# A change to a kernel

A Trainium2 kernel in Tile. Each change is traced through the code before it is run; then its result is given, and at the end why.

## The inputs

From the reference program:

~~~python
D_MODEL = 1024
BATCH = 1
SEQ = 512
DEPTH = 1
D_MIX = 1024
GDN_HEADS = 4
GDN_HEAD_DIM = 128
GDN_WIDTH = 512
GDN_CONV = 4
GDN_CHUNK = 64
DSA_HEADS = 4
DSA_HEAD_DIM = 64
DSA_WIDTH = 256
DSA_Q_RANK = 256
DSA_KV_RANK = 128
IDX_HEADS = 4
IDX_DIM = 64
DSA_TOPK_MAX = 256
Q_BLOCK = 128
CONV_CH = 256
CONV_WIDTH = 31
MEM_LEN = 256
XA_HEADS = 4
XA_HEAD_DIM = 128
XA_WIDTH = 512
D_FF = 4 * D_MODEL
EPS = 1e-6
IN_SPLITS = (3 * GDN_WIDTH, GDN_WIDTH, GDN_HEADS, GDN_HEADS,
             DSA_Q_RANK, DSA_KV_RANK, IDX_DIM, IDX_HEADS, 2 * CONV_CH)
N_IN = 3 * GDN_WIDTH + GDN_WIDTH + 2 * GDN_HEADS + DSA_Q_RANK + DSA_KV_RANK + IDX_DIM + IDX_HEADS + 2 * CONV_CH
CHUNK = 64
CONV_WIDTH_2 = D_MODEL
CONV_GROUPS = 16
CONV_K = 3
LRU_WIDTH = D_MODEL
LRU_HEADS = 16
LRU_HEAD_DIM = LRU_WIDTH // LRU_HEADS
LRU_CONV_K = 4
LRU_C = 8.0
D_FF_2 = ((-(-8 * D_MODEL // 3)) + 255) // 256 * 256
RMS_EPS = 1e-6
IN_TOTAL = sum(IN_WIDTHS)
_drawn_inputs = setup_inputs
def setup_inputs(seed=0):
    out = dict(first_inputs(seed))
    for name, value in second_inputs(seed + 1).items():
        if name != "x":
            out[name + "_2"] = value
    return out
def setup_inputs(seed=0):
    import zlib
    import numpy as np
    out = dict(_drawn_inputs(seed))
    spreads = {}
    factors = {'norm_mix': 2.742,
     'gdn_norm': 5.854,
     'dsa_q_norm': 8.0,
     'dsa_k_norm': 8.0,
     'conv_dw_b': 3.782,
     'conv_ln_g': 7.198,
     'conv_ln_b': 6.812,
     'norm_mem': 8.0,
     'norm_cross': 8.0,
     'xa_q_norm': 8.0,
     'xa_k_norm': 8.0,
     'norm_mlp': 2.82,
     'ln1_g_2': 3.825,
     'conv_b_b_2': 12.574,
     'lru_ba_2': 64.0,
     'lru_bx_2': 49.001,
     'gate_bias_2': 8.0,
     'ln2_g_2': 21.993}
    for name, (base, spread) in spreads.items():
        noise = np.random.default_rng([zlib.crc32(name.encode()), seed]).standard_normal(out[name].shape)
        drawn = base * np.exp(spread * noise) if base else spread * noise
        out[name] = __import__('jax').numpy.asarray(drawn.astype(out[name].dtype))
    for name, factor in factors.items():
        out[name] = (out[name] * factor).astype(out[name].dtype)
    return out
~~~

## The kernel

This version passes the check below. Parts that the changes do not touch are left out, as marked.

~~~python
import numpy as np
import concourse.bass as bass
import concourse.tile as tile
from concourse import mybir
F32 = mybir.dt.float32
F32R = mybir.dt.float32r
I32 = mybir.dt.int32
AF = mybir.ActivationFunctionType
ALU = mybir.AluOpType
AX = mybir.AxisListType
P = 128
T = 512
NB = T // P
KD = 8
M = 256
EPS = 1e-6
H = 4
NEG = -1.0e30
LOW = -1.0e38
GONE = -3.0e38
VEC = {}
_nv = 0
for _n, _w in (("norm_mix", 8), ("norm_mem", 8), ("norm_cross", 8), ("norm_mlp", 8), ("ln1", 8), ("ln2", 8),
               ("final", 8), ("gconv", 48), ("gnorm", 1), ("alog", 4), ("dtb", 4), ("dqn", 1), ("dkn", 1),
               ("cdw", 62), ("cdb", 2), ("clg", 2), ("clb", 2), ("xqn", 1), ("xkn", 1), ("ca", 24), ("cb", 32),
               ("cbb", 8), ("lba", 8), ("lbx", 8), ("lam", 8), ("gba", 8), ("gbb", 8)):
    VEC[_n] = (_nv, _w)
    _nv += _w
NVEC = _nv
C_ID, C_ONE, C_UP, C_GM, C_CB, C_CS, C_SEL = 0, 128, 256, 384, 512, 640, 768
C_HALF = 896
NCST = 898
FF2 = 2816
NSLOT = 77
NMM, NGT = 3, 5
def consts():
    c = np.zeros((P, NCST), np.float32)
    i = np.arange(P)
    c[:, C_ID:C_ID + P] = np.eye(P)
    c[:, C_ONE:C_ONE + P] = 1.0
    up = i[:, None] <= i[None, :]
    c[:, C_UP:C_UP + P] = up
    c[:, C_GM:C_GM + P] = np.where(up, -NEG, NEG)
    low = i[None, :] <= i[:, None]
    c[:, C_CB:C_CB + P] = np.where(low, 0.0, NEG)
    c[:, C_CS:C_CS + P] = np.where(low, 3.0e38, LOW)
    c[:64, C_HALF] = 1.0
    c[64:, C_HALF + 1] = 1.0
    c[:64, C_SEL:C_SEL + 64] = np.eye(64)
    c[:64, C_SEL + 64:C_SEL + 128] = np.eye(64)
    m = np.zeros((P, 8, P), np.int32)
    for l in range(7):
        b = i >> l
        m[:, l] = (b[:, None] % 2 == 1) & (b[None, :] == b[:, None] - 1)
    m[:, 7] = m[:, 0].T
    return c, m
def pack_w(w, cols):
    k, n = w.shape
    return np.ascontiguousarray(w.reshape(k // P, P, n // cols, cols // P, P).transpose(2, 1, 3, 0, 4)) \
        .reshape(n // cols, P, -1)
def pack_k(w, cols):
    k, n = w.shape
    return np.ascontiguousarray(w.reshape(k // P, P, n // cols, cols).transpose(2, 1, 0, 3)).reshape(n // cols, P, -1)
def lay_out(inp):
    g = {k: np.asarray(v) for k, v in inp.items()}
    f = np.float32
    a = {}
    def act(x):
        return np.ascontiguousarray(x.T.reshape(KD, P, -1).transpose(1, 0, 2))
    a["x"] = act(g["x"][0])
    a["mem"] = act(g["mem"][0])
# ... lines 72 to 89 left out
    w = g["w_in_2"][0]
    b_a, c_a, x_a, x_b, g_b, ga, gb = [w[:, i * 1024:(i + 1) * 1024] for i in range(7)]
    cx = np.concatenate([c_a.reshape(1024, 8, 1, P), x_a.reshape(1024, 8, 1, P)], axis=2).reshape(1024, 2048)
    a["w_in2"] = pack_w(np.concatenate([x_b, g_b, gb, cx, b_a, ga], axis=1), 256)
    for n in ("w_out_a_2", "w_out_b_2", "w_o_2"):
        a[n] = pack_w(g[n][0], 256)
# ... lines 96 to 108 left out
    def put(name, arr):
        o, n = VEC[name]
        v[:, o:o + n] = arr
# ... lines 112 to 121 left out
    put("cdw", g["conv_dw"][0].reshape(31, 2, P).transpose(2, 1, 0).reshape(P, 62))
    put("ca", g["conv_a_w_2"][0].reshape(3, 8, P).transpose(2, 1, 0).reshape(P, 24))
    put("cb", g["conv_b_w_2"][0].reshape(4, 8, P).transpose(2, 1, 0).reshape(P, 32))
    put("alog", np.broadcast_to(g["gdn_a_log"][0], (P, 4)))
# ... lines 126 to 129 left out
    a["cst"], a["msk"] = consts()
    return a
class Net:
    def __init__(self, nc, tc, aps):
        self.nc, self.tc, self.a = nc, tc, aps
        self.n = 0
    def t(self, pool, tag, shape=(P, T), dt=F32, bufs=None):
        self.n += 1
        kw = {} if bufs is None else {"bufs": bufs}
        return pool.tile(list(shape), dt, name=f"{tag}_{self.n}", tag=tag, **kw)
    def slot(self, tag, w=T, dt=F32):
        self.n += 1
        return self.slots.tile([P, T], dt, name=f"{tag}_{self.n}", tag="slot", bufs=NSLOT)[:, :w]
    def ps(self, tag="gt"):
        self.n += 1
        return self.psum.tile([P, T], F32, name=f"{tag}_{self.n}", tag=tag, bufs={"mm": NMM, "gt": NGT}[tag])
    def sm(self, tag, n, bufs=2):
        return self.t(self.small, tag, (P, n), F32, bufs)
    def vec(self, name, j=0, n=1):
        o = VEC[name][0] + j
        return self.vecs[:, o:o + n]
    def cst_(self, off, n=P):
        return self.cst[:, off:off + n]
    def split(self, src, scale=None, tag="hl", w=T):
        nc = self.nc
        hi, lo = self.slot(tag + "h", w, F32R), self.slot(tag + "l", w, F32R)
        if scale is None:
            nc.scalar.copy(hi, src)
            nc.vector.tensor_sub(lo, src, hi.bitcast(F32))
        else:
            nc.scalar.mul(hi, src, scale)
            nc.vector.scalar_tensor_tensor(lo, src, scale, hi.bitcast(F32), op0=ALU.mult, op1=ALU.subtract)
        return hi, lo
    def weight(self, src, size):
        nc = self.nc
        st = self.t(self.wp, "ws", (P, 2048), bufs=2)[:, :size]
        nc.sync.dma_start(st, src)
        r = []
        cut = -(-size // (2 * P)) * P
        for j in range(2):
            s = st[:, j * cut:min(size, (j + 1) * cut)]
            hi = self.t(self.wp, "wh", (P, 1024), F32R, bufs=2)[:, :s.shape[1]]
            lo = self.t(self.wp, "wl", (P, 1024), F32R, bufs=2)[:, :s.shape[1]]
            nc.scalar.copy(hi, s)
            nc.vector.tensor_sub(lo, s, hi.bitcast(F32))
            r.append((hi, lo))
        return r
    def mm3(self, ps, wh, wl, xh, xl, start, stop):
        mm = self.nc.tensor.matmul
        mm(ps, wh, xh, start=start, stop=False)
        mm(ps, wh, xl, start=False, stop=False)
        mm(ps, wl, xh, start=False, stop=stop)
    def linear(self, src, kt, cols, xs, evac, order=None):
        nt = cols // P
        order = order or range(kt)
        for c in range(src.shape[0]):
            w = self.weight(src[c], kt * cols)
            for j in range(nt):
                ps = self.ps("mm")
                for n, k in enumerate(order):
                    g, o = divmod((j * kt + k) * P, -(-kt * cols // (2 * P)) * P)
                    wh, wl = w[g]
                    s = slice(o, o + P)
                    self.mm3(ps, wh[:, s], wl[:, s], xs[k][0], xs[k][1], n == 0, n == kt - 1)
                evac(c * nt + j, ps)
    def rsqrt(self, x, scale, eps, w):
        nc = self.nc
        t = self.sm("rs_t", 32, 3)[:, :w]
        y = self.sm("rs_y", 32, 6)[:, :w]
        b = self.sm("rs_b", 32, 3)[:, :w]
        nc.vector.tensor_scalar(t, x, scale, eps, op0=ALU.mult, op1=ALU.add)
        nc.vector.tensor_scalar(y.bitcast(I32), t.bitcast(I32), -0.5, float(0x5f3759df), op0=ALU.mult, op1=ALU.add)
        nc.vector.tensor_scalar(t, t, -0.5, None, op0=ALU.mult)
        for _ in range(3):
            nc.vector.tensor_mul(b, y, y)
            nc.vector.tensor_mul(b, b, t)
            nc.vector.scalar_tensor_tensor(y, b, 1.5, y, op0=ALU.add, op1=ALU.mult)
        return y
    def bcast(self, cols, ps):
        for b, c in enumerate(cols):
            self.nc.tensor.matmul(ps[:, b * P:(b + 1) * P], c.to_broadcast([P, P]), self.cst_(C_ID),
                                  start=True, stop=True)
    def tokens(self, sq, ps, nb=NB):
        for b in range(nb):
            self.nc.tensor.matmul(ps[:, b:b + 1], sq[:, b * P:(b + 1) * P], self.cst_(C_ONE, 1),
                                  start=True, stop=True)
    def flip(self, ps, x, nb=NB):
        for b in range(nb):
            s = slice(b * P, (b + 1) * P)
            self.nc.tensor.transpose(ps[:, s], x[:, s], self.cst_(C_ID))
    def row_sums(self, ps, nb, out):
        for b in range(nb):
            s = self.t(self.small, "rsq", (P, P), F32, 2)
            self.nc.scalar.activation(s, ps[:, b * P:(b + 1) * P], AF.Square, accum_out=out[:, b:b + 1])
    def rms_start(self):
        self.acc = None
    def rms_add(self, x, w=T, eng=None):
        nc = self.nc
        s = self.slot("sq", w)
        nc.scalar.activation(s, x, AF.Square)
        if self.acc is None:
            self.acc = s
        else:
            (eng or nc.gpsimd).tensor_add(s, self.acc, s)
            self.acc = s
    def rms(self, n=T):
        ps = self.ps()
        self.tokens(self.acc, ps, n // P)
        return self.rsqrt(ps[:, :n // P], 1.0 / 1024, EPS, n // P)
    def rms_bc(self, n=T):
        y = self.rms(n)
        ps = self.ps()
        self.bcast([y[:, b:b + 1] for b in range(n // P)], ps)
        r = self.slot("rstd", n)
        self.nc.scalar.copy(r, ps[:, :n])
        return y, r
    def finish(self, i, gain):
        if i == 0:
            self.rms_start()
            self.xg = [None] * KD
        if gain is not None:
            self.xg[i] = self.split(self.x[i], self.vec(gain, i), tag="xg")
        self.rms_add(self.x[i], eng=self.nc.vector if i == KD - 1 else None)
    def build(self, out):
        tc = self.tc
        with tc.tile_pool(name="cpool", bufs=1) as self.cp, tc.tile_pool(name="wpool", bufs=2) as self.wp, \
                tc.tile_pool(name="slots", bufs=1) as self.slots, tc.tile_pool(name="small", bufs=2) as self.small, \
                tc.tile_pool(name="psum", bufs=1, space=bass.MemoryType.PSUM) as self.psum:
            self.first()
            self.second(out)
    def load_x(self):
        x = []
        for k in range(KD):
            t = self.slot("x")
            self.nc.scalar.dma_start(t, self.a["x"][:, k, :])
            x.append(t)
        return x
    def first(self):
        nc, tc = self.nc, self.tc
# ... lines 269 to 280 left out
        for k in range(KD):
            self.rms_add(x[k], eng=nc.vector)
        _, rstd = self.rms_bc()
        xn = []
        for k in range(KD):
            n = self.slot("xn")
            nc.vector.scalar_tensor_tensor(n, x[k], self.vec("norm_mix", k), rstd, op0=ALU.mult, op1=ALU.mult)
            xn.append(self.split(n, tag="xn"))
        y = self.mix(xn)
        with tc.issue_after(self.late.ins):
            self.x = self.load_x()
        def add_x(i, ps):
            nc.vector.tensor_add(self.x[i], ps, self.x[i])
            self.finish(i, "norm_cross")
        self.linear(self.a["w_out"], KD, 256, y, add_x, order=(6, 7, 4, 5, 0, 1, 2, 3))
        self.cross()
        self.mlp()
    def memory(self, mem):
        nc = self.nc
        mm = nc.tensor.matmul
        mg = []
        self.rms_start()
        for k in range(KD):
            if k % 2 == 0:
                hi, lo = self.slot("mgh", T, F32R), self.slot("mgl", T, F32R)
            s = slice(k % 2 * M, k % 2 * M + M)
            g = self.vec("norm_mem", k)
            nc.scalar.mul(hi[:, s], mem[k], g)
            nc.vector.scalar_tensor_tensor(lo[:, s], mem[k], g, hi[:, s].bitcast(F32), op0=ALU.mult, op1=ALU.subtract)
            mg.append((hi[:, s], lo[:, s]))
        for k in range(KD):
            self.rms_add(mem[k], M)
        rm = self.t(self.cp, "rm", (P, 2), F32, 1)
        nc.vector.tensor_copy(rm, self.rms(M))
        gg = self.t(self.cp, "xgg", (P, 1), F32, 1)
        nc.vector.tensor_mul(gg, self.vec("xqn"), self.vec("xkn"))
        raw = [self.slot(f"kr{j}") for j in range(2)]
        self.vx = [self.slot(f"vx{j}") for j in range(2)]
        ss = self.t(self.cp, "kss", (P, 8), F32, 1)
        def proj(src, evac):
            for c in range(2):
                w = self.weight(src[c], KD * 256)
                for j in range(2):
                    ps = self.ps("mm")
                    s = slice(j * P, (j + 1) * P)
                    for k in range(KD):
                        wh, wl = w[k // 4]
                        cs = slice(k % 4 * 256, (k % 4 + 1) * 256)
                        mm(ps[:, :M], mg[k][0][:, s], wh[:, cs], start=k == 0, stop=False)
                        mm(ps[:, :M], mg[k][0][:, s], wl[:, cs], start=False, stop=False)
                        mm(ps[:, :M], mg[k][1][:, s], wh[:, cs], start=False, stop=k == KD - 1)
                    evac(c, j, ps)
        def k_evac(c, j, ps):
            nc.scalar.mul(raw[j][:, c * 256:(c + 1) * 256], ps[:, :256], rm[:, j:j + 1])
            self.row_sums(raw[j][:, c * 256:(c + 1) * 256], 2, ss[:, j * 4 + 2 * c:j * 4 + 2 * c + 2])
        def v_evac(c, j, ps):
            nc.scalar.mul(self.vx[j][:, c * 256:(c + 1) * 256], ps[:, :256], rm[:, j:j + 1])
        proj(self.a["wk"], k_evac)
        proj(self.a["wv"], v_evac)
        r = self.rsqrt(ss, 1.0 / P, EPS, 8)
        for j in range(2):
            for h in range(H):
                s = slice(h * P, (h + 1) * P)
                nc.vector.tensor_scalar(raw[j][:, s], raw[j][:, s], r[:, j * 4 + h:j * 4 + h + 1], None, op0=ALU.mult)
        self.kx = [self.slot(f"kx{i}") for i in range(2)]
        for h in range(H):
            ps = self.ps()
            for j in range(2):
                nc.tensor.transpose(ps[:, j * P:(j + 1) * P], raw[j][:, h * P:(h + 1) * P], self.cst_(C_ID))
            nc.scalar.mul(self.kx[h // 2][:, h % 2 * M:h % 2 * M + M], ps[:, :M], gg)
    def mix(self, xn):
        nc, tc = self.nc, self.tc
        with tc.tile_pool(name="gdn", bufs=1) as self.gp:
            y = [None] * 8
            self.msk = self.t(self.gp, "msk", (P, 8, P), I32, 1)
            nc.scalar.dma_start(self.msk, self.a["msk"])
            idn = self.cst_(C_ID)[:, None, :].to_broadcast([P, NB, P])
            self.B = []
            for l in range(8):
                self.B.append(self.slot("B"))
                nc.gpsimd.tensor_copy(self.B[l].rearrange("p (b i) -> p b i", b=NB), idn)
            self.cq = []
            th = []
            qkv = {}
            self.cpad = []
            def evac(i, ps):
                if i == 0:
                    self.kab = self.slot("kab")
                    nc.scalar.copy(self.kab, ps)
                    self.gates()
                elif i < 4:
                    c = self.slot("cq")
                    nc.scalar.copy(c, ps)
                    self.cq.append(c)
                    if i == 3:
                        self.dsa_proj()
                        self.dsa_scores()
                elif 8 <= i < 10:
                    t = self.slot("th")
                    nc.scalar.activation(t, ps, AF.Tanh, scale=0.5)
                    th.append(t)
                elif 10 <= i < 12:
                    j = i - 10
                    pad = self.t(self.gp, f"cpad{j}", (P, T + 30), F32, 1)
                    nc.gpsimd.memset(pad[:, 0:30], 0.0)
                    nc.vector.scalar_tensor_tensor(pad[:, 30:], th[j], 1.0, ps, op0=ALU.add, op1=ALU.mult)
                    self.cpad.append(pad)
                    if j == 1:
                        self.conv_taps(0)
                else:
                    h, s = divmod(i - 4 if i < 8 else i - 8, 4)
                    if s < 3:
                        qkv[h, s] = self.gdn_conv(h, s, ps)
                        if s == 2:
                            qkv[h] = self.gdn_solve(h, qkv[h, 0], qkv[h, 1], qkv[h, 2])
                    else:
                        z = self.slot("z")
                        self.late = nc.scalar.activation(z, ps, AF.Silu)
                        y[h] = self.gdn_scan(h, z, qkv[h])
                        if h < 3:
                            self.dsa_select(h + 1)
                        if h == 1:
                            self.conv_taps(1)
                        if h == 2:
                            y[6], y[7] = self.conv_norm()
            self.linear(self.a["w_in"], KD, 256, xn, evac)
            y[4], y[5] = self.dsa_attend()
            return [self.split(t, tag="y") for t in y]
    def gates(self):
        nc = self.nc
        ps = self.ps()
# ... lines 412 to 414 left out
        tk = ps[:, :256].rearrange("p (b c) -> p b c", b=NB)
        sp = lambda tag, n=16: self.t(self.gp, tag, (P, n), F32, 1)
        ab = sp("ab", 48)
        abv = ab.rearrange("p (b c) -> p b c", b=NB)
# ... lines 419 to 433 left out
        nc.scalar.activation(v3(eb), abv[:, :, 4:8], AF.Exp, scale=-1.0)
        l = self.log1p(e, 16, self.gp)
        nc.vector.tensor_scalar(a, a, 0.0, None, op0=ALU.max)
        nc.vector.tensor_add(a, a, l)
# ... lines 438 to 454 left out
        nc.scalar.activation(self.el, ps2[:, 16:32], AF.Exp)
    def log1p(self, e, n, pool):
        nc = self.nc
        w, d, l, z = (self.t(pool, f"l1_{c}", (P, n), F32, 1) for c in "wdlz")
# ... lines 459 to 469 left out
    def taps(self, out, pad, w, k, bias):
        nc = self.nc
        nc.vector.tensor_scalar(out, pad[:, 0:T], w[:, 0:1], bias, op0=ALU.mult, op1=ALU.add)
        for j in range(1, k):
            nc.vector.scalar_tensor_tensor(out, pad[:, j:j + T], w[:, j:j + 1], out, op0=ALU.mult, op1=ALU.add)
    def short_conv(self, out, x, w, k, bias=0.0):
        nc = self.nc
        nc.scalar.activation(out, x, AF.Identity, scale=w[:, k - 1:k], bias=bias)
        for d in range(1, k):
            nc.vector.scalar_tensor_tensor(out[:, d:], x[:, :T - d], w[:, k - 1 - d:k - d], out[:, d:],
                                           op0=ALU.mult, op1=ALU.add)
    def gdn_conv(self, h, s, ps):
        c = self.slot("qkv")
        self.short_conv(c, ps, self.vec("gconv", (s * 4 + h) * 4, 4), 4)
        self.nc.scalar.activation(c, c, AF.Silu)
        return c
    def gdn_solve(self, h, q, k, v):
        nc = self.nc
        mm = nc.tensor.matmul
# ... lines 489 to 505 left out
        kbe, kdc, vb = self.slot("kbe"), self.slot("kdc"), self.slot("vb")
# ... lines 507 to 516 left out
        gam, qe = self.slot("gam"), self.slot("qe")
# ... lines 518 to 521 left out
        nc.scalar.activation(qe, db, AF.Exp)
        nc.vector.tensor_mul(qe, qe, q)
        kq = self.ps()
        for b in range(NB):
            mm(kq[:, sl[b]], k[:, sl[b]], q[:, sl[b]], start=True, stop=True)
        kk = self.ps()
        for b in range(NB):
            mm(kk[:, sl[b]], k[:, sl[b]], k[:, sl[b]], start=True, stop=True)
        qk = self.slot("qk")
        for b in range(NB):
            nc.vector.scalar_tensor_tensor(qk[:, sl[b]], kq[:, sl[b]], rk[:, b:b + 1], gam[:, sl[b]],
                                           op0=ALU.mult, op1=ALU.mult)
        cb = self.ps()
        self.bcast([c1[:, b:b + 1] for b in range(NB)], cb)
        nc.vector.tensor_mul(gam, gam, cb)
        at = self.slot("at")
        for b in range(NB):
            nc.vector.scalar_tensor_tensor(at[:, sl[b]], kk[:, sl[b]], rk[:, b:b + 1], gam[:, sl[b]],
                                           op0=ALU.mult, op1=ALU.mult)
        v4 = lambda t: t.rearrange("p (b i) -> p b i", b=NB)
        mk = lambda l: self.msk[:, l:l + 1, :].to_broadcast([P, NB, P])
        E, D = self.B[7], None
        nc.vector.copy_predicated(v4(E), mk(7), v4(at))
        for l in range(7):
            pp = self.ps()
            for b in range(NB):
                mm(pp[:, sl[b]], at[:, sl[b]], self.cst_(C_ID) if l == 0 else D[:, sl[b]], start=True, stop=True)
            B = self.B[l]
            nc.vector.copy_predicated(v4(B), mk(l), v4(pp))
            if l == 0:
                D = B
                continue
            if l < 6:
# ... lines 555 to 557 left out
                D = self.slot("D")
# ... lines 559 to 562 left out
            E = self.slot("E")
            nc.vector.tensor_copy(E, pe)
        pw = self.ps()
        for b in range(NB):
            mm(pw[:, sl[b]], kbe[:, sl[b]], E[:, sl[b]], start=True, stop=True)
        wt = self.slot("wt")
        nc.scalar.copy(wt, pw)
        return rq, qe, qk, kdc, vb, E, wt
    def gdn_scan(self, h, z, parts):
        nc = self.nc
        mm = nc.tensor.matmul
        rq, qe, qk, kdc, vb, E, wt = parts
        col = lambda t, b: t[:, b * 4 + h:b * 4 + h + 1]
        u, o = self.ps(), self.ps()
        vn, sums = self.slot("vn"), self.sm("oss", 4)
        S = None
        for b in range(NB):
            s = slice(b * P, (b + 1) * P)
            mm(u[:, s], E[:, s], vb[:, s], start=True, stop=b == 0)
            if b:
                mm(u[:, s], wt[:, s], S, start=False, stop=True)
            nc.vector.tensor_copy(vn[:, s], u[:, s])
            if b < NB - 1:
                ps = self.ps()
                mm(ps[:, 0:P], kdc[:, s], vn[:, s], start=True, stop=True)
            if b:
                mm(o[:, s], qe[:, s], S, start=True, stop=False)
            mm(o[:, s], qk[:, s], vn[:, s], start=b == 0, stop=True)
            if b < NB - 1:
                S2 = self.t(self.gp, "S", (P, P), F32, 4)
                if b:
                    nc.vector.scalar_tensor_tensor(S2, S, col(self.el, b), ps[:, 0:P], op0=ALU.mult, op1=ALU.add)
                else:
                    nc.vector.tensor_copy(S2, ps[:, 0:P])
                S = S2
# ... lines 598 to 602 left out
        nc.vector.tensor_mul(r, r, rq)
        on = self.slot("on")
        for b in range(NB):
            s = slice(b * P, (b + 1) * P)
            nc.scalar.mul(on[:, s], o[:, s], r[:, b:b + 1])
        ps = self.ps()
        self.flip(ps, on)
        y = self.slot("y")
        nc.vector.scalar_tensor_tensor(y, ps, self.vec("gnorm"), z, op0=ALU.mult, op1=ALU.mult)
        return y
    def conv_taps(self, j):
        nc = self.nc
        if j == 0:
            self.hw = self.t(self.gp, "cdwh", (P, 62), F32, 1)
            nc.vector.tensor_scalar(self.hw, self.vec("cdw", 0, 62), 0.5, None, op0=ALU.mult)
            self.cvo = []
        o = self.slot("cvo")
        self.taps(o, self.cpad[j], self.hw[:, 31 * j:31 * j + 31], 31, self.vec("cdb", j))
        self.cvo.append(o)
    def conv_norm(self):
        nc = self.nc
        y = [self.slot("y") for _ in range(2)]
        for e in range(2):
            ps = self.ps()
            for b in range(2):
                for j in range(2):
                    t = (2 * e + b) * P
                    nc.tensor.transpose(ps[:, (2 * b + j) * P:(2 * b + j + 1) * P], self.cvo[j][:, t:t + P],
                                        self.cst_(C_ID))
            n = self.slot("cn")
            for b in range(2):
                st, mv = self.sm("bst", 6), self.sm("bmv", 2)
                c = slice(2 * b * P, 2 * (b + 1) * P)
                nc.vector.bn_stats(st, ps[:, c])
                nc.vector.bn_aggr(mv, st)
                r = self.rsqrt(mv[:, 1:2], 1.0, EPS, 1)
                nc.vector.tensor_scalar(n[:, c], ps[:, c], mv[:, 0:1], r, op0=ALU.subtract, op1=ALU.mult)
            pt = self.ps()
            for j in range(2):
                for b in range(2):
                    nc.tensor.transpose(pt[:, (2 * j + b) * P:(2 * j + b + 1) * P],
                                        n[:, (2 * b + j) * P:(2 * b + j + 1) * P], self.cst_(C_ID))
            for j in range(2):
                nc.scalar.activation(y[j][:, 2 * e * P:2 * (e + 1) * P], pt[:, 2 * j * P:2 * (j + 1) * P], AF.Silu,
                                     scale=self.vec("clg", j), bias=self.vec("clb", j))
        return y
    def dsa_proj(self):
        nc = self.nc
        W = {}
        for n, w in (("w_qb", 512), ("w_qi", 512), ("w_kvb", 192)):
# ... lines 653 to 655 left out
        mm = nc.tensor.matmul
        self.qd, self.qi = [], []
        ss = self.t(self.gp, "dss", (P, 20), F32, 1)
        for n, dst in (("w_qi", self.qi), ("w_qb", self.qd)):
            for j in range(2):
                ps = self.ps("mm")
# ... lines 662 to 666 left out
        ps = self.ps("mm")
        mm(ps, self.cst[0:64, C_SEL:C_SEL + P], self.kab[0:64, :], start=True, stop=True)
        self.ki = self.slot("kidx")
        nc.scalar.copy(self.ki, ps)
        self.kdn = self.slot("kdn")
        pk = self.ps("mm")
        mm(pk, W["w_kvb"][:, 0:P], ckv, start=True, stop=True)
        nc.scalar.copy(self.kdn, pk)
        sq = [self.slot("dsq") for _ in range(3)]
        for j in range(2):
            nc.scalar.activation(sq[j], self.qd[j], AF.Square)
        nc.scalar.activation(sq[2], self.kdn, AF.Square)
        pt = self.ps()
        for b in range(NB):
            t = slice(b * P, (b + 1) * P)
            for j in range(2):
                c = b * 4 + 2 * j
                mm(pt[:, c:c + 2], sq[j][:, t], self.cst_(C_HALF, 2), start=True, stop=True)
            mm(pt[:, 16 + b:17 + b], sq[2][:, t], self.cst_(C_HALF, 1), start=True, stop=True)
        r = self.rsqrt(pt[:, 0:20], 1.0 / 64, EPS, 20)
        self.rqd = self.t(self.gp, "rqd", (P, 16), F32, 1)
        nc.vector.tensor_scalar(self.rqd, r[:, 0:16], 0.125, None, op0=ALU.mult)
        bc = self.ps()
        self.bcast([r[:, 16 + b:17 + b] for b in range(NB)], bc)
        gg = self.t(self.gp, "dgg", (P, 1), F32, 1)
        nc.vector.tensor_mul(gg, self.vec("dqn"), self.vec("dkn"))
        nc.vector.scalar_tensor_tensor(self.kdn, self.kdn, gg, bc, op0=ALU.mult, op1=ALU.mult)
        pv = self.ps()
        for b in range(NB):
            mm(pv[:, b * 64:(b + 1) * 64], ckv[:, b * P:(b + 1) * P], W["w_kvb"][:, P:P + 64],
               start=True, stop=True)
        self.vd = self.slot("vd", 256)
        nc.scalar.copy(self.vd, pv[:, 0:256])
    def dsa_scores(self):
        nc = self.nc
        self.bias = {}
        for b in range(1, NB):
            n = (b + 1) * P
            t = slice(b * P, (b + 1) * P)
            sc = self.slot("sc", n)
            for h in range(H):
                e = slice(64 * (h % 2), 64 * (h % 2) + 64)
                ps = self.ps()
                nc.tensor.matmul(ps[:, :n], self.qi[h // 2][e, t], self.ki[e, 0:n], start=True, stop=True)
                r = self.slot("rl", n)
                nc.scalar.activation(r, ps[:, :n], AF.Relu)
                w = self.widx[:, b * 4 + h:b * 4 + h + 1]
                if h == 0:
                    nc.vector.tensor_scalar(sc, r, w, None, op0=ALU.mult)
                else:
                    nc.vector.scalar_tensor_tensor(sc, r, w, sc, op0=ALU.mult, op1=ALU.add)
            nc.vector.tensor_tensor(sc[:, b * P:], sc[:, b * P:], self.cst_(C_CS), op=ALU.min)
            self.bias[b] = sc
    def dsa_select(self, b):
        nc = self.nc
        sc = self.bias[b]
        for _ in range(16):
            m8 = self.sm("m8", 8, 3)
            nc.vector.max(m8, sc)
            nc.vector.match_replace(sc, m8, sc, GONE)
        nc.vector.tensor_scalar(sc, sc, -2.0e38, NEG, op0=ALU.is_gt, op1=ALU.mult)
    def dsa_attend(self):
        nc = self.nc
        mm = nc.tensor.matmul
        yt = [self.slot("y") for _ in range(2)]
        for b in range(NB):
            n = (b + 1) * P
            t = slice(b * P, (b + 1) * P)
            po = self.ps()
            for h in range(H):
                e = slice(64 * (h % 2), 64 * (h % 2) + 64)
                c = b * 4 + h
                ps = self.ps()
                mm(ps[:, :n], self.qd[h // 2][e, t], self.kdn[e, 0:n], start=True, stop=True)
                lg = self.slot("lg", n)
                mx, nb, sm = self.sm("mx", 1, 6), self.sm("nb", 1, 6), self.sm("sm", 1, 6)
                bias = self.cst_(C_CB) if b == 0 else self.bias[b]
                nc.vector.tensor_tensor_reduce(lg, ps[:, :n], bias, 1.0, GONE, ALU.add, ALU.max, mx)
                nc.vector.scalar_tensor_tensor(nb, mx, -1.0, self.rqd[:, c:c + 1], op0=ALU.mult, op1=ALU.mult)
                nc.scalar.activation(lg, lg, AF.Exp, bias=nb, scale=self.rqd[:, c:c + 1], accum_out=sm)
                nc.vector.reciprocal(sm, sm)
                nc.vector.tensor_scalar(lg, lg, sm, None, op0=ALU.mult)
                pt = self.ps()
                self.flip(pt, lg, b + 1)
                pr = self.slot("pr", n)
                nc.scalar.copy(pr, pt[:, :n])
                for j in range(b + 1):
                    mm(po[e, (h // 2) * P:(h // 2 + 1) * P], self.vd[:, j * 64:(j + 1) * 64],
                       pr[:, j * P:(j + 1) * P], start=j == 0, stop=j == b)
            for j in range(2):
                nc.scalar.copy(yt[j][:, t], po[:, j * P:(j + 1) * P])
        return yt
    def cross(self):
        nc = self.nc
        mm = nc.tensor.matmul
        rs = self.sm("rsx", 4)
        nc.vector.tensor_copy(rs, self.rms())
        rs2 = self.sm("rsx2", 4)
        nc.vector.tensor_mul(rs2, rs, rs)
        qx, fx = [], []
        def q_evac(i, ps):
            q = self.slot("qx")
            nc.scalar.copy(q, ps)
            pt = self.ps()
            self.flip(pt, q)
            f, o = self.sm("gf", 4), self.sm("fx", 4, 4)
            self.row_sums(pt, NB, f)
            nc.vector.tensor_mul(f, rs2, f)
            r = self.rsqrt(f, 1.0 / P, EPS, 4)
            nc.vector.scalar_tensor_tensor(o, r, P ** -0.5, rs, op0=ALU.mult, op1=ALU.mult)
            qx.append(q)
            fx.append(o)
        self.linear(self.a["wq"], KD, 256, self.xg, q_evac)
        yx = []
        for h in range(H):
            kx = self.kx[h // 2][:, h % 2 * M:h % 2 * M + M]
            pr = [self.slot("px") for _ in range(2)]
            for b in range(NB):
                ps = self.ps()
                mm(ps[:, :M], qx[h][:, b * P:(b + 1) * P], kx, start=True, stop=True)
                mx, nb, sm = self.sm("mx", 1, 6), self.sm("nb", 1, 6), self.sm("sm", 1, 6)
                nc.vector.reduce_max(mx, ps[:, :M], axis=AX.X)
                nc.vector.scalar_tensor_tensor(nb, mx, -1.0, fx[h][:, b:b + 1], op0=ALU.mult, op1=ALU.mult)
                lg = self.slot("lg", M)
                nc.scalar.activation(lg, ps[:, :M], AF.Exp, bias=nb, scale=fx[h][:, b:b + 1], accum_out=sm)
                nc.vector.reciprocal(sm, sm)
                nc.vector.tensor_scalar(lg, lg, sm, None, op0=ALU.mult)
                pt = self.ps()
                self.flip(pt, lg, 2)
                for j in range(2):
                    (nc.scalar.copy if j else nc.vector.tensor_copy)(pr[j][:, b * P:(b + 1) * P],
                                                                     pt[:, j * P:(j + 1) * P])
            po = self.ps()
            for j in range(2):
                mm(po, self.vx[j][:, h * P:(h + 1) * P], pr[j], start=j == 0, stop=j == 1)
            yx.append(self.split(po, tag="yx"))
        def add_x(i, ps):
            nc.vector.tensor_add(self.x[i], ps, self.x[i])
            self.finish(i, "norm_mlp")
        self.linear(self.a["wo"], 4, 512, yx, add_x)
    def mlp(self):
        nc = self.nc
        _, rstd = self.rms_bc()
        nc.vector.tensor_mul(rstd, rstd, rstd)
        xg = self.xg
        for part in range(4):
            hid = []
            def up(i, ps):
                r = self.slot("tmp")
                self.late = nc.scalar.activation(r, ps, AF.Relu)
                nc.vector.tensor_mul(r, r, r)
                hid.append(self.split(r, tag="hid"))
            def down(i, ps):
                d = self.slot("tmp")
                nc.vector.tensor_mul(d, ps, rstd)
                (nc.vector if part == 3 else nc.gpsimd).tensor_add(self.x[i], self.x[i], d)
                if part == 3:
                    self.finish(i, "ln1")
            self.linear(self.a["w1"][4 * part:4 * part + 4], KD, 256, xg, up)
            self.linear(self.a["w2"][4 * part:4 * part + 4], 8, 256, hid, down)
    def second(self, out):
        nc, tc = self.nc, self.tc
        xg = self.xg
        _, rstd = self.rms_bc()
        with tc.tile_pool(name="b2", bufs=1) as bp:
            c4 = self.t(bp, "c4", (P, 8), F32, 1)
            c4n = self.t(bp, "c4n", (P, 8), F32, 1)
            hb = self.t(bp, "hb", (P, 16), F32, 1)
            nm = self.t(bp, "nlam", (P, 8), F32, 1)
            em = self.t(bp, "elam", (P, 8), F32, 1)
            lam = self.vec("lam", 0, 8)
            nc.vector.tensor_scalar(nm, lam, -1.0, None, op0=ALU.mult)
            nc.vector.tensor_tensor(em, nm, lam, op=ALU.max)
            nc.scalar.activation(em, em, AF.Exp, scale=-1.0)
            l = self.log1p(em, 8, bp)
            nc.vector.tensor_scalar(nm, nm, 0.0, None, op0=ALU.max)
            nc.vector.tensor_add(l, l, nm)
            nc.vector.tensor_scalar(c4, l, -4.0, None, op0=ALU.mult)
            nc.vector.tensor_scalar(c4n, l, 4.0, None, op0=ALU.mult)
            nc.vector.tensor_scalar(hb, self.vec("lba", 0, 16), 0.5, None, op0=ALU.mult)
            hgb = self.t(bp, "hgb", (P, 16), F32, 1)
            nc.vector.tensor_scalar(hgb, self.vec("gba", 0, 16), 0.5, None, op0=ALU.mult)
            LW = {}
            for n in ("lwa", "lwx"):
                for e in range(2):
                    LW[n, e] = self.slot(n)
                    with tc.issue_after(self.late.ins):
                        nc.scalar.dma_start(LW[n, e], self.a[n][:, 4 * e:4 * e + 4, :].rearrange("p j c -> p (j c)"))
            hs, ya, yb, mg = [None] * 8, [None] * 8, [None] * 8, [None] * 8
            hold, gates = {}, {}
            last = {}
            def lru(j, ps):
                x = self.slot("xb")
                nc.vector.tensor_mul(x, ps, rstd)
                u = self.slot("lu")
                self.short_conv(u, x, self.vec("cb", 4 * j, 4), 4, bias=self.vec("cbb", j))
                pr, pi = self.ps(), self.ps()
                nc.tensor.matmul(pr, LW["lwa", j // 4][:, j % 4 * P:(j % 4 + 1) * P], u, start=True, stop=True)
                nc.tensor.matmul(pi, LW["lwx", j // 4][:, j % 4 * P:(j % 4 + 1) * P], u, start=True, stop=True)
                tr, ti = self.slot("tr"), self.slot("ti")
                nc.scalar.activation(tr, pr, AF.Tanh, scale=0.5, bias=hb[:, j:j + 1])
                nc.scalar.activation(ti, pi, AF.Tanh, scale=0.5, bias=hb[:, 8 + j:9 + j])
                a = self.slot("la")
                nc.scalar.activation(a, tr, AF.Exp, scale=c4[:, j:j + 1], bias=c4[:, j:j + 1])
                last["act"] = nc.scalar.activation(tr, tr, AF.Tanh, scale=c4n[:, j:j + 1], bias=c4n[:, j:j + 1])
                nc.vector.scalar_tensor_tensor(u, ti, 1.0, u, op0=ALU.add, op1=ALU.mult)
                nc.scalar.activation(ti, a, AF.Square)
                nc.vector.scalar_tensor_tensor(tr, ti, 1.0, tr, op0=ALU.add, op1=ALU.mult)
                hs[j] = (a, tr, u)
            def lru2():
                with tc.issue_after(last["act"].ins):
                    for j in range(8):
                        a, th, u = hs[j]
                        last["act2"] = nc.scalar.activation(th, th, AF.Sqrt, scale=0.25)
                        nc.vector.tensor_mul(u, u, th)
                        nc.vector.tensor_tensor_scan(th, a, u, 0.0, op0=ALU.mult, op1=ALU.add)
                        hs[j] = th
            def gate(i, g, j, ps):
                o = self.slot("gate")
                nc.vector.tensor_mul(o, ps, rstd)
                nc.scalar.activation(o, o, AF.Tanh, scale=0.5, bias=hgb[:, 8 * g + j:8 * g + j + 1])
                gates[g, j] = o
            def evac_b(i, ps):
                g, j = divmod(i, 8)
                if g == 0:
                    lru(j, ps)
                    if j == 7:
                        lru2()
                elif g == 1:
                    t = self.slot("tmp")
                    nc.vector.tensor_mul(t, ps, rstd)
                    with tc.issue_after(last["act2"].ins):
                        nc.scalar.activation(t, t, AF.Gelu_apprx_tanh)
                    nc.vector.tensor_mul(t, t, hs[j])
                    yb[j] = self.split(t, tag="yb")
                elif g == 2:
                    gate(i, 1, j, ps)
                else:
                    j, s = divmod(i - 24, 2)
                    t = self.slot("tmp")
                    nc.vector.tensor_mul(t, ps, rstd)
                    if s == 0:
                        hold["c"] = t
                        return
                    nc.vector.tensor_mul(t, t, hold["c"])
                    o = self.slot("ca")
                    self.short_conv(o, t, self.vec("ca", 3 * j, 3), 3)
                    hs[j] = o
            def evac_a(i, ps):
                g, j = divmod(i, 8)
                if g == 0:
                    t = self.slot("tmp")
                    nc.vector.tensor_mul(t, ps, rstd)
                    nc.vector.tensor_mul(t, t, hs[j])
                    ya[j] = self.split(t, tag="ya")
                else:
                    gate(i, 0, j, ps)
            def out_b(i, ps):
                g = gates[1, i]
                nc.vector.scalar_tensor_tensor(g, g, 1.0, ps, op0=ALU.add, op1=ALU.mult)
            def out_a(i, ps):
                g = gates[0, i]
                nc.vector.scalar_tensor_tensor(g, g, 1.0, ps, op0=ALU.add, op1=ALU.mult)
                nc.vector.tensor_add(g, g, gates[1, i])
                mg[i] = self.split(g, tag="mg")
            self.linear(self.a["w_in2"][:20], KD, 256, xg, evac_b)
            self.linear(self.a["w_out_b_2"], KD, 256, yb, out_b)
            self.linear(self.a["w_in2"][20:], KD, 256, xg, evac_a)
            self.linear(self.a["w_out_a_2"], KD, 256, ya, out_a)
        def add_half(i, ps):
            nc.vector.scalar_tensor_tensor(self.x[i], ps, 0.5, self.x[i], op0=ALU.mult, op1=ALU.add)
            self.finish(i, "ln2")
        self.linear(self.a["w_o_2"], KD, 256, mg, add_half)
        xg = self.xg
        _, rstd = self.rms_bc()
        for half in range(2):
            hid = []
            st = {}
            def up(i, ps):
                if i % 2 == 0:
                    st["s"] = self.slot("sg")
                    nc.vector.tensor_mul(st["s"], ps, rstd)
                    nc.scalar.activation(st["s"], st["s"], AF.Silu)
                else:
                    u = self.slot("tmp")
                    nc.vector.tensor_mul(u, ps, st["s"])
                    hid.append(self.split(u, tag="fh"))
            def down(i, ps):
                d = self.slot("tmp")
                nc.vector.tensor_mul(d, ps, rstd)
                (nc.vector if half else nc.gpsimd).tensor_add(self.x[i], self.x[i], d)
                if half:
                    self.finish(i, None)
            self.linear(self.a["wgu"][11 * half:11 * half + 11], KD, 256, xg, up)
            self.linear(self.a["wd"][8 * half:8 * half + 8], 11, P, hid, down)
        _, rstd = self.rms_bc()
        for k in range(KD):
            o = self.slot("out")
            nc.vector.scalar_tensor_tensor(o, self.x[k], self.vec("final", k), rstd, op0=ALU.mult, op1=ALU.mult)
            nc.sync.dma_start(out[:, k, :], o)
def kernel(**inputs):
    import concourse.bacc as bacc
    from concourse.bass_utils import run_bass_kernel_spmd
    arrays = lay_out(inputs)
    nc = bacc.Bacc("TRN2", target_bir_lowering=False, num_devices=1)
    aps = {n: nc.dram_tensor(f"in_{n}", v.shape, mybir.dt.from_np(v.dtype), kind="ExternalInput").ap()
           for n, v in arrays.items()}
    out = nc.dram_tensor("out_0", (P, KD, T), F32, kind="ExternalOutput").ap()
    with tile.TileContext(nc) as tc:
        Net(nc, tc, aps).build(out)
    r = run_bass_kernel_spmd(nc, [{f"in_{n}": v for n, v in arrays.items()}], core_ids=[0])
    y = r.results[0]["out_0"]
    return np.ascontiguousarray(y.transpose(2, 1, 0).reshape(1, T, KD * P))
~~~

## The check

Each version is built for the chip and then run in the instruction-level simulator with its race detector on. The run must end, and the outputs must be finite and agree with the reference within bounds. A version can fail by a data race, a semaphore race, a deadlock, NaN or inf, wrong values, a read of memory that it has not written, or a refusal by the build. The simulator fills memory that was never written with NaN and refuses most reads of bytes that still belong to an earlier tile. Tile gives a tile its slot at its first write; tiles of one tag take their slots in the order in which the code first writes them, while other ready work may be reordered; a deadlock over slots is found when the kernel is built. The race detector takes semaphore waits and drains, with what follows from them, as order. Queue order serves between TensorE's matmuls and transposes, except in the row-tile case below; on another engine it does not order a compute instruction's write after an earlier compute instruction's read, whatever the distance. It also counts as data races, when nothing orders them, two engines on one PSUM bank and 32-partition quadrant, reads included; two matmuls from different row tiles of one tiling mode into one bank and quadrant; and two Pool instructions in which different Q7 cores both read or both write the same 16 partitions, the cores being counted from each operand's start partition. A wait on an engine's compute instruction covers its earlier compute instructions. Most reads of SBUF or PSUM bytes last written under another tensor's name are refused, padding included.

## Change 1, to the kernel above

~~~diff
--- before.py
+++ after.py
@@ -1,3 +1,4 @@
+from contextlib import contextmanager
 import numpy as np
 import concourse.bass as bass
 import concourse.tile as tile
@@ -31,8 +32,11 @@
 C_HALF = 896
 NCST = 898
 FF2 = 2816
-NSLOT = 77
-NMM, NGT = 3, 5
+NSLOT = 45
+BANKS = {"mm": 3, "gt": 3, "ga": 2}
+STORE = {n: g for g, names in (
+    ("io", "qkv z"), ("gdn", "kbe kdc vb gam qe qk at D E wt vn on"), ("att", "rl lg pr px"),
+    ("bb", "B"), ("hid", "hidh hidl fhh fhl"), ("tmp", "tmp sg out"), ("two", "ybh ybl yah yal ca")) for n in names.split()}
 def consts():
     c = np.zeros((P, NCST), np.float32)
     i = np.arange(P)
@@ -139,10 +143,17 @@
         return pool.tile(list(shape), dt, name=f"{tag}_{self.n}", tag=tag, **kw)
     def slot(self, tag, w=T, dt=F32):
         self.n += 1
-        return self.slots.tile([P, T], dt, name=f"{tag}_{self.n}", tag="slot", bufs=NSLOT)[:, :w]
+        store = STORE.get(tag, "slot")
+        pool, n = (self.slots, NSLOT) if store == "slot" else (self.part, self.rows[store])
+        return pool.tile([P, T], dt, name=f"{tag}_{self.n}", tag=store, bufs=n)[:, :w]
+    @contextmanager
+    def stores(self, **rows):
+        with self.tc.tile_pool(name="part", bufs=1) as self.part:
+            self.rows = rows
+            yield
     def ps(self, tag="gt"):
         self.n += 1
-        return self.psum.tile([P, T], F32, name=f"{tag}_{self.n}", tag=tag, bufs={"mm": NMM, "gt": NGT}[tag])
+        return self.psum.tile([P, T], F32, name=f"{tag}_{self.n}", tag=tag, bufs=BANKS[tag])
     def sm(self, tag, n, bufs=2):
         return self.t(self.small, tag, (P, n), F32, bufs)
     def vec(self, name, j=0, n=1):
@@ -293,8 +304,10 @@
             nc.vector.tensor_add(self.x[i], ps, self.x[i])
             self.finish(i, "norm_cross")
         self.linear(self.a["w_out"], KD, 256, y, add_x, order=(6, 7, 4, 5, 0, 1, 2, 3))
-        self.cross()
-        self.mlp()
+        with self.stores(att=8):
+            self.cross()
+        with self.stores(hid=20, tmp=4):
+            self.mlp()
     def memory(self, mem):
         nc = self.nc
         mm = nc.tensor.matmul
@@ -350,7 +363,7 @@
             nc.scalar.mul(self.kx[h // 2][:, h % 2 * M:h % 2 * M + M], ps[:, :M], gg)
     def mix(self, xn):
         nc, tc = self.nc, self.tc
-        with tc.tile_pool(name="gdn", bufs=1) as self.gp:
+        with tc.tile_pool(name="gdn", bufs=1) as self.gp, self.stores(io=6, gdn=13, att=4, bb=8):
             y = [None] * 8
             self.msk = self.t(self.gp, "msk", (P, 8, P), I32, 1)
             nc.scalar.dma_start(self.msk, self.a["msk"])
@@ -623,7 +636,7 @@
         nc = self.nc
         y = [self.slot("y") for _ in range(2)]
         for e in range(2):
-            ps = self.ps()
+            ps = self.ps("ga")
             for b in range(2):
                 for j in range(2):
                     t = (2 * e + b) * P
@@ -637,7 +650,7 @@
                 nc.vector.bn_aggr(mv, st)
                 r = self.rsqrt(mv[:, 1:2], 1.0, EPS, 1)
                 nc.vector.tensor_scalar(n[:, c], ps[:, c], mv[:, 0:1], r, op0=ALU.subtract, op1=ALU.mult)
-            pt = self.ps()
+            pt = self.ps("ga")
             for j in range(2):
                 for b in range(2):
                     nc.tensor.transpose(pt[:, (2 * j + b) * P:(2 * j + b + 1) * P],
@@ -676,7 +689,7 @@
         for j in range(2):
             nc.scalar.activation(sq[j], self.qd[j], AF.Square)
         nc.scalar.activation(sq[2], self.kdn, AF.Square)
-        pt = self.ps()
+        pt = self.ps("ga")
         for b in range(NB):
             t = slice(b * P, (b + 1) * P)
             for j in range(2):
@@ -686,12 +699,12 @@
         r = self.rsqrt(pt[:, 0:20], 1.0 / 64, EPS, 20)
         self.rqd = self.t(self.gp, "rqd", (P, 16), F32, 1)
         nc.vector.tensor_scalar(self.rqd, r[:, 0:16], 0.125, None, op0=ALU.mult)
-        bc = self.ps()
+        bc = self.ps("ga")
         self.bcast([r[:, 16 + b:17 + b] for b in range(NB)], bc)
         gg = self.t(self.gp, "dgg", (P, 1), F32, 1)
         nc.vector.tensor_mul(gg, self.vec("dqn"), self.vec("dkn"))
         nc.vector.scalar_tensor_tensor(self.kdn, self.kdn, gg, bc, op0=ALU.mult, op1=ALU.mult)
-        pv = self.ps()
+        pv = self.ps("ga")
         for b in range(NB):
             mm(pv[:, b * 64:(b + 1) * 64], ckv[:, b * P:(b + 1) * P], W["w_kvb"][:, P:P + 64],
                start=True, stop=True)
@@ -706,7 +719,7 @@
             sc = self.slot("sc", n)
             for h in range(H):
                 e = slice(64 * (h % 2), 64 * (h % 2) + 64)
-                ps = self.ps()
+                ps = self.ps("ga")
                 nc.tensor.matmul(ps[:, :n], self.qi[h // 2][e, t], self.ki[e, 0:n], start=True, stop=True)
                 r = self.slot("rl", n)
                 nc.scalar.activation(r, ps[:, :n], AF.Relu)
@@ -732,11 +745,11 @@
         for b in range(NB):
             n = (b + 1) * P
             t = slice(b * P, (b + 1) * P)
-            po = self.ps()
+            po = self.ps("ga")
             for h in range(H):
                 e = slice(64 * (h % 2), 64 * (h % 2) + 64)
                 c = b * 4 + h
-                ps = self.ps()
+                ps = self.ps("ga")
                 mm(ps[:, :n], self.qd[h // 2][e, t], self.kdn[e, 0:n], start=True, stop=True)
                 lg = self.slot("lg", n)
                 mx, nb, sm = self.sm("mx", 1, 6), self.sm("nb", 1, 6), self.sm("sm", 1, 6)
@@ -746,7 +759,7 @@
                 nc.scalar.activation(lg, lg, AF.Exp, bias=nb, scale=self.rqd[:, c:c + 1], accum_out=sm)
                 nc.vector.reciprocal(sm, sm)
                 nc.vector.tensor_scalar(lg, lg, sm, None, op0=ALU.mult)
-                pt = self.ps()
+                pt = self.ps("ga")
                 self.flip(pt, lg, b + 1)
                 pr = self.slot("pr", n)
                 nc.scalar.copy(pr, pt[:, :n])
@@ -828,7 +841,7 @@
         nc, tc = self.nc, self.tc
         xg = self.xg
         _, rstd = self.rms_bc()
-        with tc.tile_pool(name="b2", bufs=1) as bp:
+        with tc.tile_pool(name="b2", bufs=1) as bp, self.stores(two=24, tmp=4):
             c4 = self.t(bp, "c4", (P, 8), F32, 1)
             c4n = self.t(bp, "c4n", (P, 8), F32, 1)
             hb = self.t(bp, "hb", (P, 16), F32, 1)
@@ -873,9 +886,9 @@
                 nc.scalar.activation(ti, a, AF.Square)
                 nc.vector.scalar_tensor_tensor(tr, ti, 1.0, tr, op0=ALU.add, op1=ALU.mult)
                 hs[j] = (a, tr, u)
-            def lru2():
+            def lru2(half):
                 with tc.issue_after(last["act"].ins):
-                    for j in range(8):
+                    for j in range(4 * half, 4 * half + 4):
                         a, th, u = hs[j]
                         last["act2"] = nc.scalar.activation(th, th, AF.Sqrt, scale=0.25)
                         nc.vector.tensor_mul(u, u, th)
@@ -890,8 +903,8 @@
                 g, j = divmod(i, 8)
                 if g == 0:
                     lru(j, ps)
-                    if j == 7:
-                        lru2()
+                    if j % 4 == 3:
+                        lru2(j // 4)
                 elif g == 1:
                     t = self.slot("tmp")
                     nc.vector.tensor_mul(t, ps, rstd)
@@ -939,6 +952,10 @@
         self.linear(self.a["w_o_2"], KD, 256, mg, add_half)
         xg = self.xg
         _, rstd = self.rms_bc()
+        with self.stores(hid=24, tmp=5):
+            self.ffn(xg, rstd, out)
+    def ffn(self, xg, rstd, out):
+        nc = self.nc
         for half in range(2):
             hid = []
             st = {}
~~~

### Trace

1. The diff, hunk by hunk.
- Import of `contextmanager`.
- `NSLOT` 77 to 45. `BANKS` gives mm 3, gt 3, ga 2. `STORE` maps tags to new stores.
- `slot` picks `self.slots` or `self.part`; `stores` opens pool "part"; `ps` takes bufs from `BANKS`.
- `first`: `cross` under att=8, `mlp` under hid=20, tmp=4.
- `mix`: io=6, gdn=13, att=4, bb=8 beside pool "gdn".
- `conv_norm`, the end of `dsa_proj`, `dsa_scores`, `dsa_attend`: PSUM tag "ga".
- `second`: two=24, tmp=4; `lru2(half)` runs after j=3 and j=7.
- The final block moves into `ffn` under hid=24, tmp=5.

2. Space. A slot is 512 × 4 = 2048 bytes per partition. Formerly 77 slots. Now mix 45+31=76, cross 53, mlp 69, second 73, ffn 74. Every phase is below the passing 77 beside the same other pools. PSUM: 3+3+2=8 banks, all of them, as 3+5 was. It fits.

3. Does each mapped tag meet an open pool with its key in `rows`? mix uses "qkv z" (io), the gdn names, "rl lg pr" (att), "B" (bb). cross uses "px" and "lg". mlp uses "hidh hidl" and "tmp". second uses "tmp", "ca", and "ybh ybl yah yal" from `split(tag="yb")` and `split(tag="ya")`. ffn uses "sg", "tmp", "fhh fhl" and "out". Printed slots outside these blocks ("x", "xn", "rstd", "sq", "kr", "vx", "kx", "xgh") fall back to "slot". The left-out lines of `first`, `gates` and `gdn_solve` may name other tags and are not guessed.

4. Is a part tile read after its pool closes? mix returns `split(t, tag="y")`, tags yh/yl, in the slot store. cross keeps `self.xg` and `self.x`, both slot. second passes `mg` (mgh/mgl) and `self.x` onward, both slot; `yb`, `ya` and `ca` are consumed inside. None escapes.

5. Slot store in mix. xn pairs 16, vx 2, kx 2 = 20. kab and three cq give 24. dsa_proj is partly left out; its printed tiles are qi 2, qd 2, kidx 1, kdn 1, dsq 3, vd 1. Even with three slots for `W`, the count is about 37. After the scores: 20 + qd 2 + kdn + vd + sc 3 = 27. Late on, y 0..2, y6, y7, cvo 2 and cn add 8, giving 35. Below 45.

6. The w_out linear, the tightest place there. At i=6 the matmuls for i=7 still need all 16 y halves. Live: y 16, x 8, vx and kx 4, xg 2×7=14, `self.acc` and the new "sq" 2. Sum 44, against 45. At i=7 all y readers precede `evac` in code order, so the count drops: 8+4+16+2=30. First writes follow code order, so no later tile can take the last slot out of turn. Closed with one to spare.

7. cross: x 8, xg 16, vx/kx 4, qx 4 = 32. Then wo: x 8, yx 8, xg 16, sq 2 = 34. att: two px and one lg, against 8. mlp: x 8, rstd 1, xg 16, sq 2 = 27; the old xg is last read by part 3's `up`, before `down` writes new ones. hid: 8 tiles ×2 = 16 ≤ 20, and each part's `down` finishes reading before the next `up` in code order. tmp holds one at a time.

8. second, lru. Base: x 8, xg 16, rstd 1 = 25; LW 4 gives 29. At j=3: three finished triples 9, then lu, tr, ti, la (xb dead after `short_conv`) = 42. If `lru2` still waited for j=7 the count would be 29+21+4=54, so the halving matters. `lru2(0)` leaves four th; LW[.,0] is dead after j=3, leaving 2. At j=7: 25+2+4+9+4=44 ≤ 45. It fits by one.

9. Do the halves disturb values or edges? `range(4 * half, 4 * half + 4)` covers 0..3 then 4..7; `hs[j]` becomes th once each. `last["act"]` at j=3 and j=7 is an earlier ACT instruction, so `issue_after` points backward only. The Gelu waits behind `act2` of j=7. The scan initial is 0.0 per j, with no carry across j. No cycle.

10. Rest of second. Slot: th 8 over 25 = 33; gates[1] 8 = 33 once th is consumed; gates[0] later = 41. out_a: x 8, rstd 1, gates 16 and growing mg 16 stay at 41 or less. "two": yb 16 plus ca 8 = 24 exactly at i=39. `out_b` reads all yb before `evac_a`. There ca j is consumed by `tensor_mul(t, t, hs[j])` before ya j is split, so 24 is not exceeded. tmp: `hold["c"]` plus one t = 2 ≤ 4. add_half at i=6: 16+8+14+2=40.

11. ffn. `wgu` half has 11 chunks, 22 calls, 11 u tiles: 22 ≤ 24. tmp: sg and tmp = 2. "out" rows rotate as the DMA read ends. `nc = self.nc` is defined; the closures use `rstd` before it is rebound for the final scale. Order is unchanged.

12. gdn store. kbe, kdc, vb, gam, qe, qk, at: 7. In the loop: kbe, kdc, vb, qe, qk, at, D old/new, E old/new = 10; in the scan, six parts plus vn and on = 8. Against 13. The left-out solve lines may differ. io: q, k, v, z = 4 ≤ 6. att in mix: lg and pr = 2. bb: eight B, held throughout.

13. PSUM tag gt with 3. In `gdn_scan`, u, o and ps: first writes run u, ps0, o, ps1, ps2. ps1 needs ps0's bank, whose reader `tensor_copy(S2, ps[:, 0:P])` is already traced. Three live, three banks. In the solve, kq/kk then kk/cb = 2. lru: pr and pi = 2. cross: ps then pt, then po. The left-out psum lines of `gdn_solve` remain open.

14. Tag ga with 2. `dsa_attend` names po, ps and pt: too many? po's first write is `mm(po[e, ...` after `scalar.copy(pr, ...)` has read pt. For h=1: po and ps; the reduce frees ps, then pt takes its bank; then po alone. At most 2. The next b's ps follows the yt copies in turn. `conv_norm`: ps and pt, two. dsa_proj: pt, bc, pv in turn.

15. Row tiles in `dsa_scores`: e alternates 0..63 and 64..127, each head in its own tile. A bank is reused only after the Relu that read it, and that Relu waited for the matmul. po keeps the full K=128 row tile, and `start` groups over its columns complete one after another. The Trainium skill's rule that `first_mm` clears bits and not data is harmless here, since each earlier group is done.

16. Weighing: every printed store stays within its rows, with three tight points (44 of 45 twice, 24 of 24). The riskiest new access is la of j=7 in the slot store, closed by `lru2(j // 4)` having run at j=3. The three-bank gt in the left-out solve lines is the residual risk. The forecast is a pass.

Verdict before the run: it passes the check (chance of passing: 86 in 100).

### Result

The version passed the check.

## Why change 1 passed

A near version deadlocked:

~~~text
DeadlockException: Deadlock detected!
Tile lu_1561_7106 (needed by I-7107, InstActivation from kernel.py::491) is waiting for a slot of tag 'lru' of pool 'part' (bufs=4); all of that tag's slots are held by la_1558_7073, lu_1553_7060, tr_1556_7069, xb_1560_7104.
Tile ws_1643_7531 (needed by I-7532, InstDMACopy from kernel.py::178) is waiting for a slot of tag 'ws' of pool 'wpool' (bufs=2); all of that tag's slots are held by ws_1609_7329, ws_1630_7455.
Tile mm_1601_7283 (needed by I-7284, InstMatmult from kernel.py::191) is waiting for a slot of tag 'mm' of pool 'psum' (bufs=3); all of that tag's slots are held by mm_1572_7135, mm_1580_7181, mm_1593_7237.
[cut]
~~~

From that version to this one:

~~~diff
--- before.py
+++ after.py
@@ -37,6 +37,5 @@
 STORE = {n: g for g, names in (
     ("io", "qkv z"), ("gdn", "kbe kdc vb gam qe qk at D E wt vn on"), ("att", "rl lg pr px"),
-    ("bb", "B"), ("hid", "hidh hidl fhh fhl"), ("tmp", "tmp sg out"), ("two", "ybh ybl yah yal ca"),
-    ("lru", "xb lu tr ti la")) for n in names.split()}
+    ("bb", "B"), ("hid", "hidh hidl fhh fhl"), ("tmp", "tmp sg out"), ("two", "ybh ybl yah yal ca")) for n in names.split()}
 def consts():
     c = np.zeros((P, NCST), np.float32)
@@ -843,5 +842,5 @@
         xg = self.xg
         _, rstd = self.rms_bc()
-        with tc.tile_pool(name="b2", bufs=1) as bp, self.stores(two=24, lru=4, tmp=3):
+        with tc.tile_pool(name="b2", bufs=1) as bp, self.stores(two=24, tmp=4):
             c4 = self.t(bp, "c4", (P, 8), F32, 1)
             c4n = self.t(bp, "c4n", (P, 8), F32, 1)
@@ -888,7 +887,7 @@
                 nc.vector.scalar_tensor_tensor(tr, ti, 1.0, tr, op0=ALU.add, op1=ALU.mult)
                 hs[j] = (a, tr, u)
-            def lru2():
+            def lru2(half):
                 with tc.issue_after(last["act"].ins):
-                    for j in range(8):
+                    for j in range(4 * half, 4 * half + 4):
                         a, th, u = hs[j]
                         last["act2"] = nc.scalar.activation(th, th, AF.Sqrt, scale=0.25)
@@ -905,6 +904,6 @@
                 if g == 0:
                     lru(j, ps)
-                    if j == 7:
-                        lru2()
+                    if j % 4 == 3:
+                        lru2(j // 4)
                 elif g == 1:
                     t = self.slot("tmp")
~~~

The riskiest place is the live set of `lru`. Each call leaves `hs[j] = (a, tr, u)`, three tiles, of which a and u are retired only by `lru2`, while tr lives on as th. The near version put "xb lu tr ti la" in a store with `lru=4` and called `lru2()` only when `j == 7`. Its message shows la, lu and tr of one head plus the next head's xb filling all four slots while that head's lu waits. The code settles this: no earlier slot can free until `lru2`, whose Sqrt stands under `tc.issue_after(last["act"].ins)` and so behind the Tanh of j=7, and that head's tiles take their slots only after the waiting lu. The ws and mm lines of the message are likely the queue backing up behind it.

Here the five tags fall to `"slot"` with `NSLOT = 45`, and `if j % 4 == 3:` retires four heads at a time. Live at the first write of la of j=7: x 8, xg 16, rstd 1, th 4, three triples 9, and lu, tr, ti, la 4, which is 42; the second-half LW were last read by that head's two matmuls. With `lru2` left to j=7 in the 45-slot store, the same sum is 25+21+4=50, and 25+2+15+4=46, with the second-half LW still live, is already too many at j=5 (not run). That a slot is given at first write comes from the check's text; that tiles with readers still to come keep their slots is what the message shows.

On a chip. No chip run of this version is shown, and a pass in the simulator leaves that open.

The trace in hindsight. The forecast was right. Step 8 decided it: the count at j=7 fits, with the halving named as necessary. Its numbers are too high, because it keeps LW tiles past their last reader, the matmuls that come before tr. At la of j=3 the first-half LW are dead, so its 42 is 40. At la of j=7 all four LW are dead, so its 44 is 42, which fits by three and not by one, and its "the count would be 29+21+4=54" is 25+21+4=50. The conclusion stands. Step 16's "three tight points" counts the lru one as 44 of 45, where it is 42, and leaves out bb, 8 of 8. Steps 5, 12 and 13 leaned on left-out lines of `dsa_proj` and `gdn_solve`; the pass settles that their slots and the three gt banks suffice for the build.

To carry over. When tiles move into a smaller store, count what each loop trip leaves live until a later batch retires it, at the last trip before that batch, dropping operands whose last reader has passed.
